# A change to a kernel

A Trainium2 kernel in Tile. Each change is traced through the code before it is run; then its result is given, and at the end why.

## The inputs

From the reference program:

~~~python
D_MODEL = 1024
BATCH = 1
SEQ = 512
DEPTH = 1
GRID_W = 64
HEAD_DIM = 64
A_HEADS = D_MODEL // (2 * HEAD_DIM)
A_KV_HEADS = A_HEADS // 4
A_WINDOW = 128
A_BLOCK = 128
B_HEADS = D_MODEL // (2 * HEAD_DIM)
B_KH_MAX = 8
B_KW = 16
D_FF = 4 * D_MODEL
EPS = 1e-6
A_WIDTH = A_HEADS * HEAD_DIM
A_KV_WIDTH = A_KV_HEADS * HEAD_DIM
B_WIDTH = B_HEADS * HEAD_DIM
IN_WIDTH = A_WIDTH + 2 * A_KV_WIDTH + 3 * B_WIDTH + 2 * D_MODEL
DEPTH_2 = 2
N_Q_HEADS = 8
N_KV_HEADS = 2
GQA_GROUP = N_Q_HEADS // N_KV_HEADS
ATTN_WIDTH = N_Q_HEADS * HEAD_DIM
KV_WIDTH = N_KV_HEADS * HEAD_DIM
N_CONV_GROUPS = 8
CONV_WIDTH = N_CONV_GROUPS * HEAD_DIM
MIX_WIDTH = ATTN_WIDTH + CONV_WIDTH
CONV_K = 3
WINDOW = 128
BLOCK = 128
D_FF_2 = 2816
NORM_EPS = 1e-6
Q_END = ATTN_WIDTH
K_END = Q_END + KV_WIDTH
V_END = K_END + KV_WIDTH
CB_END = V_END + CONV_WIDTH
CC_END = CB_END + CONV_WIDTH
CH_END = CC_END + CONV_WIDTH
IN_WIDTH_2 = CH_END
_drawn_inputs = setup_inputs
def setup_inputs(seed=0):
    out = dict(first_inputs(seed))
    for name, value in second_inputs(seed + 1).items():
        if name != "x":
            out[name + "_2"] = value
    return out
def setup_inputs(seed=0):
    import zlib
    import numpy as np
    out = dict(_drawn_inputs(seed))
    spreads = {}
    factors = {'norm_mix': 5.75,
     'b_gate': 21.407,
     'sink': 8.0,
     'rpb': 4.143,
     'attn_sink_2': 3.43,
     'norm_mlp': 6.297}
    for name, (base, spread) in spreads.items():
        noise = np.random.default_rng([zlib.crc32(name.encode()), seed]).standard_normal(out[name].shape)
        drawn = base * np.exp(spread * noise) if base else spread * noise
        out[name] = __import__('jax').numpy.asarray(drawn.astype(out[name].dtype))
    for name, factor in factors.items():
        out[name] = (out[name] * factor).astype(out[name].dtype)
    return out
~~~

## The kernel

This version passes the check below. Parts that the changes do not touch are left out, as marked.

~~~python
from contextlib import ExitStack
import numpy as np
import concourse.bass as bass
import concourse.tile as tile
from concourse import mybir
from concourse._compat import with_exitstack
F32 = mybir.dt.float32
F32R = mybir.dt.float32r
AF = mybir.ActivationFunctionType
ALU = mybir.AluOpType
PSUM = bass.MemoryType.PSUM
P = 128
S = 512
H = S // 2
D = 1024
KC = D // P
HD = 64
EPS = 1e-6
BIG = 1.0e30
QS = HD ** -0.5
UNIT = 1024
RAW_BUFS = 5
RING = 7
AHEAD = 5
TR_LAG = 2
VEC_NAMES = [("norm_mix", 0), ("norm_mlp", 0), ("norm_final", None),
             ("ffn1_norm_2", 0), ("ffn1_norm_2", 1), ("mix_norm_2", 0), ("mix_norm_2", 1),
             ("ffn2_norm_2", 0), ("ffn2_norm_2", 1), ("final_norm_2", None)]
VEC = {v: i for i, v in enumerate(VEC_NAMES)}
V_BG = 8 * len(VEC_NAMES)
V_CV = V_BG + 16
V_N = V_CV + 24
PRODUCTS = (1, 2, 6, 7, 5, 4, 3)
MIX1_HEAD = [("qa", 0), ("ka",), ("va",)]
FILL_AB = [("qa", 1), ("ga", 0), ("ga", 1), ("qa", 2), ("ga", 2), ("qa", 3), ("ga", 3), ("ga", 4),
# ... lines 36 to 38 left out
GB_ORDER = []
# ... lines 40 to 43 left out
FILL_C = [("q", 1), ("cc", 0), ("ch", 0), ("q", 2), ("cb", 0), ("cc", 1), ("q", 3), ("ch", 1), ("cb", 1)]
FILL_C += [(t, c) for c in (2, 3) for t in ("cc", "ch", "cb")]
def cut(sizes):
    ends = np.cumsum(sizes)
    return [list(range(e - n, e)) for e, n in zip(ends, sizes)]
SLICES1 = cut([4, 4, 6, 6, 6, 6])
SLICES2 = cut([4, 6, 6, 6])
def ffn_order(slices, pairs):
    steps = []
    first = pairs(slices[0])
    a, b = first[0], first[1]
    steps += [("P", a, 1), ("P", b, 1), ("P", a, 2), ("P", b, 2), ("norm", 0), ("P", a, 6), ("P", a, 7), ("norm", 1)]
    steps += [("P", a, p) for p in PRODUCTS[4:]] + [("P", b, p) for p in PRODUCTS[2:]]
    steps += [("P", p, k) for p in first[2:] for k in PRODUCTS]
    for s in range(1, len(slices)):
        ps = pairs(slices[s])
        atoms = [("D", s - 1, n, part) for n in range(KC) for part in range(2)]
        places, done = 3 * len(ps), 0
        for i, p in enumerate(ps):
            for j, group in enumerate(((1, 2), (6, 7), (5, 4))):
                steps += [("P", p, k) for k in group]
                upto = len(atoms) * (3 * i + j + 1) // places
                steps += atoms[done:upto]
                done = upto
            steps.append(("P", p, 3))
    s = len(slices) - 1
    for g in (range(0, 3), range(3, 6), range(6, 8)):
        steps += [("D", s, n, part) for part in range(2) for n in g]
    return steps
def pairs1(ms):
    return [ms[i] for i in range(0, len(ms), 2)]
def pairs2(ms):
    return list(ms)
def _two_heads(base, c):
    a = np.arange(HD)
    return np.concatenate([base + HD * c + a, base + HD * (c + 4) + a])
def _block(base, c):
    return base + P * c + np.arange(P)
def weight_plan():
# ... lines 83 to 85 left out
    items, blocks = [], {}
    def tile_(key, arr, layer, r, c, parts=(0, 1)):
        blocks[key] = (arr, layer, r, [c])
        items.extend((key, p) for p in parts)
    for key in MIX1_HEAD + FILL_AB + GB_ORDER:
# ... lines 91 to 98 left out
    for n in range(KC):
        tile_(("wo", n), "w_out", 0, rows, _block(0, n))
    def ffn(name, slices, pairs, ups, down, layer):
        for step in ffn_order(slices, pairs):
            if step[0] == "P":
                key = (name, "P", step[1])
                blocks[key] = (None, layer, rows, ups(step[1]))
                items.append((key, step[2]))
            elif step[0] == "D":
                key = (name, "D", step[1], step[2])
                blocks[key] = (down, layer, np.concatenate([_block(0, k) for k in slices[step[1]]]), [_block(0, step[2])])
                items.append((key, step[3]))
# ... lines 111 to 123 left out
    units, where = [], {}
    for key, _ in items:
        if key in where:
# ... lines 127 to 140 left out
    return items, blocks, units, where
def pair_unit(unit, blocks):
    return unit[0][0] in ("w_up", "ffn1_wg_2", "ffn1_wu_2", "ffn2_wg_2", "ffn2_wu_2")
def dist_a():
    d = np.abs(np.arange(P)[:, None] + P - np.arange(3 * P)[None, :]).astype(np.float32)
    return np.where(d <= 128, d, BIG).astype(np.float32)
def dist_c():
    d = np.arange(P)[:, None] + P - np.arange(2 * P)[None, :]
    return np.where((d >= 0) & (d < 128), d, BIG).astype(np.float32)
def mask_b():
    out = np.zeros((P, 2, 48), np.float32)
    for v, i in enumerate((0, 3)):
        c = np.arange(16) + 16 * i
        start = np.clip(c - 8, 0, 48)
        ca = np.arange(48) + 16 * (i - 1)
        ok = (ca[None] >= start[:, None]) & (ca[None] < start[:, None] + 16)
        out[:, v] = np.repeat(np.where(ok, 0.0, -BIG).astype(np.float32), 8, axis=0)
    return out.reshape(P, 2 * 48)
@with_exitstack
def two_blocks(ctx, tc, plan, xT, wstream, vecs, sinks, rpb_g, dists, masks, outT):
    nc = tc.nc
    items, blocks, units, where = plan
    cst = ctx.enter_context(tc.tile_pool(name="cst", bufs=1))
    raw_p = ctx.enter_context(tc.tile_pool(name="raw", bufs=RAW_BUFS))
    wt_p = ctx.enter_context(tc.tile_pool(name="wt", bufs=RING))
    ft_p = ctx.enter_context(tc.tile_pool(name="ft", bufs=5))
    at_p = ctx.enter_context(tc.tile_pool(name="at", bufs=3))
    sm_p = ctx.enter_context(tc.tile_pool(name="sm", bufs=3))
    acc_p = ctx.enter_context(tc.tile_pool(name="acc", bufs=3, space=PSUM))
    y_p = ctx.enter_context(tc.tile_pool(name="yp", bufs=1, space=PSUM))
    sp_p = ctx.enter_context(tc.tile_pool(name="sp", bufs=2, space=PSUM))
    ctx.enter_context(tc.manual_schedule())
    xt = cst.tile([P, KC, S], F32, name="xt")
    x = [xt[:, n, :] for n in range(KC)]
    slot = [cst.tile([P, S], F32R, name=f"r{n}") for n in range(50)]
    pth = cst.tile([P, 768], F32R, name="pth")
    ptl = cst.tile([P, 768], F32R, name="ptl")
    slot += [pth[:, :S], ptl[:, :S]]
    inv = cst.tile([P, S], F32, name="inv")
    inv2 = cst.tile([P, S], F32, name="inv2")
    vec = cst.tile([P, V_N], F32, name="vec")
    ident = cst.tile([P, P], F32, name="ident")
    ones = cst.tile([P, P], F32, name="ones")
    onec = cst.tile([P, 1], F32, name="onec")
    dummy = cst.tile([P, 1], F32, name="dummy")
    epst = cst.tile([P, 1], F32, name="epst")
    dst = cst.tile([P, 640], F32, name="dst")
    msk = cst.tile([P, 2, 48, 1], F32, name="msk")
    snk = cst.tile([P, 3, 8], F32, name="snk")
    nsnk = cst.tile([P, 3, 8], F32, name="nsnk")
    hbg = cst.tile([P, 16], F32, name="hbg")
    gfg = cst.tile([P, KC], F32, name="gfg")
    sqa = inv
    free = list(range(16, 52))
    def take(n, late=False):
        ids = [i for i in free if i >= 28] if late else list(free)
        got = ids[:n]
        assert len(got) == n, "no free slot"
        for i in got:
            free.remove(i)
        return got
    def give(ids):
        free.extend(ids)
        free.sort()
    def pair_of(ids):
        return slot[ids[0]], slot[ids[1]]
    xh = [slot[2 * n] for n in range(KC)]
    xl = [slot[2 * n + 1] for n in range(KC)]
    xop = list(zip(xh, xl))
    xs = []
    for i in range(4):
        s = slot[7 * i:7 * i + 7]
        lo, hi = slice(0, H), slice(H, S)
        xs.append({"b11": (s[0][:, lo], s[1][:, lo]), "t1": (s[0][:, hi], s[1][:, hi]),
                   "b21": (s[2][:, lo], s[3][:, lo]), "b22": (s[2][:, hi], s[3][:, hi]),
                   "t2": (s[4][:, lo], s[5][:, lo]), "t3": (s[4][:, hi], s[5][:, hi]),
                   "t4": (s[6][:, lo], s[6][:, hi]), "slots": s})
    st = {"unit": 0, "split": 0, "next": 0, "off": 0}
    raw, ready, live, sums_of, uses = {}, {}, set(), {}, {}
    for key, _ in items:
        for u, _ in where[key]:
            uses[u] = uses.get(u, 0) + 1
    def load_unit():
        u = st["unit"]
        if u >= len(units):
            return
        st["unit"] += 1
        w = sum(len(b[2]) for b in units[u])
        r = raw_p.tile([P, UNIT], F32, tag="raw", name=f"raw{u}")
        src = wstream[st["off"]: st["off"] + P * w].rearrange("(p f) -> p f", p=P)
        st["off"] += P * w
        nc.sync.dma_start(r[:, :w], src)
        raw[u] = r
    def parts_of(key, part):
        nk = len(blocks[key][2]) // P
        h = nk // 2
        return (0, h) if part == 0 else (h, nk)
    def split_item(idx):
        key, part = items[idx]
        h = wt_p.tile([P, S], F32R, tag="wh", name=f"wh{idx}")
        lo = wt_p.tile([P, S], F32R, tag="wl", name=f"wl{idx}")
        if blocks[key][0] is not None:
            (u, off), = where[key]
            k0, k1 = parts_of(key, part)
            src = raw[u][:, off + P * k0:off + P * k1]
        else:
            ra, rb = raw[where[key][0][0]], raw[where[key][1][0]]
            a11, a12, a21, a22 = ra[:, :S], ra[:, S:], rb[:, :S], rb[:, S:]
            new = sums_of.setdefault(key, {})
            def combine(name, p, q, op):
                new[name] = t = at_p.tile([P, 768], F32, tag="t", name=f"{name}_{idx}")[:, :S]
                nc.vector.tensor_tensor(t, p, q, op)
            if part == 6:
                combine("s1", a21, a22, ALU.add)
                combine("s2", new["s1"], a11, ALU.subtract)
            elif part == 7:
                combine("s3", a11, a21, ALU.subtract)
            elif part == 3:
                combine("s4", a12, new["s2"], ALU.subtract)
            src = {1: a11, 2: a12, 4: a22, 5: new.get("s1"), 6: new.get("s2"), 7: new.get("s3"), 3: new.get("s4")}[part]
        w = src.shape[1]
        nc.scalar.copy(h[:, :w], src)
        nc.vector.tensor_tensor(lo[:, :w], src, h[:, :w].bitcast(F32), ALU.subtract)
        ready[idx] = (h, lo)
        for u, _ in where[key]:
            uses[u] -= 1
            if uses[u] == 0:
                raw.pop(u)
                freed.append(u)
        while freed and min(freed) == st["oldest"]:
            freed.remove(st["oldest"])
            st["oldest"] += 1
            load_unit()
    freed = []
    st["oldest"] = 0
    def split_to(idx):
        oldest = min(live) if live else st["next"]
        idx = min(idx, oldest + RING - 1, len(items) - 1)
        while st["split"] <= idx:
            split_item(st["split"])
            st["split"] += 1
    def item(key, part, ahead=None):
        idx = st["next"]
        assert items[idx] == (key, part), (items[idx], (key, part))
        live.add(idx)
        split_to(idx + (AHEAD if ahead is None else ahead))
        st["next"] += 1
        return idx
    def done(idx):
        live.discard(idx)
        ready.pop(idx)
    class Tile:
        def __init__(self, key, opnd, pool=None):
            self.key, self.opnd, self.n, self.got = key, opnd, 0, {}
            pool, tag = pool or (acc_p, "acc")
            self.ps = pool.tile([P, S], F32, tag=tag, name="_".join(str(k) for k in key).replace("(", "").replace(")", ""))
        def fetch(self, part):
            self.got[part] = item(self.key, part)
        def mm(self, order):
            for kc in order:
                part = 0 if kc < parts_of(self.key, 0)[1] else 1
                for p in range(part + 1):
                    if p not in self.got:
                        self.fetch(p)
                h, lo = ready[self.got[part]]
                k0, k1 = parts_of(self.key, part)
                c = slice((kc - k0) * P, (kc - k0) * P + P)
                hx, lx = self.opnd[kc]
                self.n += 1
                end = self.n == len(self.opnd)
                nc.tensor.matmul(self.ps, h[:, c], hx, start=(self.n == 1), stop=False)
                nc.tensor.matmul(self.ps, h[:, c], lx, start=False, stop=False)
                nc.tensor.matmul(self.ps, lo[:, c], hx, start=False, stop=end)
            if self.n == len(self.opnd):
                for i in self.got.values():
                    done(i)
        def mm_part(self, part):
            k0, k1 = parts_of(self.key, part)
            self.mm(range(k0, k1))
    deferred, evacs = [], []
    def flush():
        todo, deferred[:] = deferred[:], []
        for f in todo:
            f()
    def evacuate():
        todo, evacs[:] = evacs[:], []
        for f in todo:
            f()
    def linear(key, opnd, evac):
        t = Tile(key, opnd)
        t.mm(range(len(opnd)))
        flush()
        evac(t.ps)
    def halves(key, opnd, evac):
        held = {}
        def one():
            held["t"] = Tile(key, opnd)
            held["t"].mm_part(0)
        def two():
            held["t"].mm_part(1)
            flush()
            evacuate()
            evacs.append(lambda: evac(held["t"].ps))
        return [one, two]
    def linear2(keys, opnd, evs, order, late, after=None):
        n_e = len(order) - late
        t0 = Tile(keys[0], opnd)
        t0.mm(order[:n_e])
        t1 = Tile(keys[1], opnd)
        t1.mm(order[:n_e])
        if n_e:
            t0.mm(order[n_e:])
            t1.mm(order[n_e:])
        else:
            for t in (t0, t1):
                t.fetch(0)
                t.fetch(1)
            for kc in order:
                t0.mm([kc])
                t1.mm([kc])
        if after:
            second = after()
            t2 = Tile(keys[2], opnd)
            t2.mm(order[:3])
            second()
            evs[0](t0.ps)
            evs[1](t1.ps)
            t2.mm(order[3:])
            evs[2](t2.ps)
        else:
            evs[0](t0.ps)
            evs[1](t1.ps)
    def ft(name):
        return ft_p.tile([P, S], F32, tag="ft", name=name)
    def big(tag, name):
        return at_p.tile([P, 768], F32, tag=tag, name=name)
    def split_act(src, hi, lo):
        nc.scalar.copy(hi, src)
        nc.vector.tensor_tensor(lo, src, hi.bitcast(F32), ALU.subtract)
    def bank(name, wide=False):
        t = sp_p.tile([P, 1024], F32, tag="sp", name=name)
        return t if wide else t[:, :512]
    def bank_y(name):
        return y_p.tile([P, 512], F32, tag="y", name=name)
    sums, xg = {}, {}
    def squares(n, acc, key, scale=None, adder=None, apart=False):
        sq = acc if n == 0 else ft(f"sq{key}{n}")
        if scale is None:
            nc.scalar.activation(sq, x[n], AF.Square)
        else:
            nc.scalar.activation(sq, x[n], AF.Square, scale=scale)
        def add():
            if n == KC - 1 and apart:
                sums[key] = (acc, sq)
                return
            sums[key] = (acc,)
            if n:
                (adder or nc.vector).tensor_tensor(acc, acc, sq, ALU.add)
        return add
    def prep(n, gcols, adder=None):
        g = gcols[:, n:n + 1]
        add = squares(n, sqa, "a", adder=adder)
        nc.scalar.activation(xh[n], x[n], AF.Copy, scale=g)
        nc.vector.scalar_tensor_tensor(xl[n], x[n], g, xh[n].bitcast(F32), ALU.mult, ALU.subtract)
        add()
    def prep_last(n, gcols):
        add = squares(n, sqa, "a", apart=True)
        nc.scalar.activation(x[n], x[n], AF.Copy, scale=gcols[:, n:n + 1])
        add()
    def prep_pairs(n, gcols, second=None):
        g = gcols[:, n:n + 1]
        d = xs[n % 4]
        s = d["slots"]
        lo, hi = slice(0, H), slice(H, S)
        if n < 4:
            t = big("bias" if n < 3 else "t", f"xg{n}")
            xg[n] = (t[:, 0:H], t[:, 2 * H:])
            nc.scalar.activation(t[:, H:2 * H], x[n][:, lo], AF.Copy, scale=g)
            nc.scalar.activation(t[:, 0:H], x[n][:, hi], AF.Copy, scale=g)
            nc.vector.tensor_tensor(t[:, 2 * H:], t[:, 0:H], t[:, H:2 * H], ALU.subtract)
            nc.scalar.copy(s[0], t[:, H:])
            nc.vector.tensor_tensor(s[1], t[:, H:], s[0].bitcast(F32), ALU.subtract)
            add = squares(n, sqa, "a", None if second is None else second[0][:, n:n + 1])
        else:
            b12, t1 = xg.pop(n - 4)
            b = ft(f"xg{n}")
            nc.scalar.activation(b, x[n], AF.Copy, scale=g)
            nc.scalar.copy(s[2], b)
            t = ft(f"t23_{n}")
            u = ft(f"t4_{n}")
            nc.vector.tensor_tensor(t[:, lo], b[:, hi], t1, ALU.subtract)
            nc.vector.tensor_tensor(t[:, hi], b[:, hi], b12, ALU.subtract)
            nc.vector.tensor_tensor(s[3], b, s[2].bitcast(F32), ALU.subtract)
            nc.scalar.copy(s[4], t)
            nc.vector.tensor_tensor(u[:, lo], b[:, lo], t[:, lo], ALU.subtract)
            add = squares(n, sqa, "a", None if second is None else second[0][:, n:n + 1])
            nc.vector.tensor_tensor(s[5], t, s[4].bitcast(F32), ALU.subtract)
            nc.scalar.copy(s[6][:, lo], u[:, lo])
            nc.vector.tensor_tensor(s[6][:, hi], u[:, lo], s[6][:, lo].bitcast(F32), ALU.subtract)
        add()
        if second is not None:
            squares(n, second[1], "f")()
    def var_of(vp, *keys):
        for m, key in enumerate(keys):
            two = sums.pop(key)
            for i in range(4):
                for j, acc in enumerate(two):
                    nc.tensor.matmul(vp[:, 4 * m + i:4 * m + i + 1], acc[:, P * i:P * i + P], onec,
                                     start=(j == 0), stop=(j == len(two) - 1))
        return vp
    def diagonal(v4):
        dg = ft("dg")
        nc.vector.tensor_tensor(dg.rearrange("p (i t) -> p i t", i=4), ident[:, None, :].to_broadcast([P, 4, P]),
                                v4[:, :, None].to_broadcast([P, 4, P]), ALU.mult)
        return dg
    def spread(dg, sp):
        nc.tensor.matmul(sp, ones, dg, start=True, stop=True)
        return sp
    def make_inv(new_bank=bank, copy=True):
        vp = var_of(new_bank("varp"), "a")
        v4 = sm_p.tile([P, 4], F32, tag="v4", name="v4")
        nc.scalar.activation(v4, vp[:, 0:4], AF.Sqrt, bias=epst)
        nc.vector.reciprocal(v4, v4)
        dg = diagonal(v4)
        def second():
            sp = spread(dg, new_bank("spread"))
            if copy:
                nc.scalar.copy(inv, sp)
            return sp
        return second
    def preload(func):
        nc.scalar.activation(dummy, epst, func)
    def vcols(key):
        o = 8 * VEC[key]
        return vec[:, o:o + 8]
    def make_attention(kind, q, k, v, y, bias_of, sink_idx, band):
        def keys(i):
            return [i + b for b in band if 0 <= i + b < 4]
        state = {}
        def qk(s):
            c, i = divmod(s, 4)
            ks = keys(i)
            n = P * len(ks)
            sp = bank(f"s{kind}{s}", True).rearrange("p (g k) -> p g k", g=2)
            qh, ql = q(c)
            kh, kl = k(c)
# ... lines 487 to 492 left out
            bt = bias_of(c, i)
            t = big("t", f"t{kind}{s}").rearrange("p (g k) -> p g k", g=2)
            mx = sm_p.tile([P, 8], F32, tag="mx", name=f"mx{kind}{s}")
            for g in range(2):
                nc.vector.tensor_tensor_reduce(
                    out=t[:, g, :n], in0=sp[:, g, :n], in1=bt[:, g, :n], scale=1.0, scalar=-3.0e38,
                    op0=ALU.add, op1=ALU.max, accum_out=mx[:, g:g + 1])
            nm = mx[:, 2:4]
            if sink_idx is None:
                nc.vector.tensor_scalar(nm, mx[:, 0:2], -1.0, None, ALU.mult)
            else:
                sv = snk[:, sink_idx, :].rearrange("p (g c) -> p c g", g=2)[:, c, :]
                nsv = nsnk[:, sink_idx, :].rearrange("p (g c) -> p c g", g=2)[:, c, :]
                nc.vector.scalar_tensor_tensor(nm, mx[:, 0:2], -1.0, nsv, ALU.mult, ALU.min)
                nc.vector.tensor_tensor(mx[:, 4:6], nm, sv, ALU.add)
            state[s] = (t, mx, n, ks)
        def soft(s):
            t, mx, n, ks = state[s]
            if sink_idx is not None:
                nc.scalar.activation(mx[:, 6:8], mx[:, 4:6], AF.Exp)
            den = sm_p.tile([P, 4], F32, tag="den", name=f"den{kind}{s}")
            for g in range(2):
                nc.scalar.activation(t[:, g, :n], t[:, g, :n], AF.Exp, bias=mx[:, 2 + g:3 + g],
                                     accum_out=den[:, g:g + 1])
            def rest():
                if sink_idx is not None:
                    nc.vector.tensor_tensor(den[:, 0:2], den[:, 0:2], mx[:, 6:8], ALU.add)
                nc.vector.reciprocal(den[:, 2:4], den[:, 0:2])
                for g in range(2):
                    nc.vector.tensor_scalar(t[:, g, :n], t[:, g, :n], den[:, 2 + g:3 + g], None, ALU.mult)
            return rest
        def tr(s):
            t, mx, n, ks = state[s]
            pp = bank(f"pt{kind}{s}", True)
            pv = pp.rearrange("p (j g q) -> p j g q", g=2, q=P)
            for j in range(len(ks)):
                for g in range(2):
                    nc.tensor.transpose(pv[:, j, g, :], t[:, g, P * j:P * j + P], ident)
            w = 256 * len(ks)
            split_act(pp[:, :w], pth[:, :w], ptl[:, :w])
            state[s] = ks
# ... lines 534 to 554 left out
    def run_attention(steps, fillers, needs, head=1):
        n = len(steps)
        slots = n + TR_LAG + 1
        hold = [50, 51]
        assert all(i in free for i in hold)
# ... lines 560 to 563 left out
        def fill():
            if not parts:
                key, c, make = queue.pop(0)
                fs = make()
                parts.extend((key if i == len(fs) - 1 else None, c / len(fs), f) for i, f in enumerate(fs))
            key, c, f = parts.pop(0)
            cost[0] += c
            f()
            have.add(key)
        def fill_to(share, slack):
            while (queue or parts) and cost[0] < total * share - slack:
                fill()
        for _ in range(2 * head):
# ... lines 577 to 601 left out
        give(hold)
    def scaled(ps, name, scale=1.0):
        t = ft(name)
        if scale == 1.0:
            nc.vector.tensor_tensor(t, ps, inv, ALU.mult)
        else:
            nc.vector.scalar_tensor_tensor(t, ps, scale, inv, ALU.mult, ALU.mult)
        return t
    def scaled_by_columns(ps, name, scale=1.0):
        t = ft(name)
        nc.vector.scalar_tensor_tensor(
            t.rearrange("p (c r) -> p r c", r=8), ps.rearrange("p (r c) -> p r c", r=8), scale,
            inv.rearrange("p (r c) -> p r c", r=8), ALU.mult, ALU.mult)
        return t
    def ev_split(ids, scale=1.0, turn=scaled):
        def f(ps):
            split_act(turn(ps, "evs", scale), slot[ids[0]], slot[ids[1]])
        return f
    def ev_v(ids, turn=scaled):
        def f(ps):
            t = turn(ps, "evv")
            def to_tokens():
                vp = bank("vtr")
                for j in range(4):
                    nc.tensor.transpose(vp[:, P * j:P * j + P], t[:, P * j:P * j + P], ident)
                split_act(vp, slot[ids[0]], slot[ids[1]])
            deferred.append(to_tokens)
        return f
    def y_plain(ids, frees, when_done=None):
        def f(c, ip, yp):
            if c not in ids:
                ids[c] = take(2, late=True)
            hi, lo = pair_of(ids[c])
            cs = slice(256 * ip, 256 * ip + 256)
            for g in range(2):
                r = slice(HD * g, HD * g + HD)
                src = yp[r, :, g, :]
                nc.scalar.copy(hi[r, cs].rearrange("p (a q) -> p a q", a=2), src)
                nc.vector.tensor_tensor(lo[r, cs].rearrange("p (a q) -> p a q", a=2), src,
                                        hi[r, cs].rearrange("p (a q) -> p a q", a=2).bitcast(F32), ALU.subtract)
            if ip == 1:
                give(frees(c))
                if c == 3 and when_done is not None:
                    when_done.append(True)
        return f
    def ev_res(n, scale, prepare):
        def f(ps):
            nc.vector.scalar_tensor_tensor(x[n], ps, scale, x[n], ALU.mult, ALU.add)
            if prepare:
                prepare(n)
        return f
# ... lines 653 to 660 left out
    for _ in range(RAW_BUFS - 2):
# ... lines 662 to 686 left out
    def ev_ga(n):
        def f(ps):
            nc.scalar.activation(mg[n], scaled(ps, "evg"), AF.Tanh, scale=0.5, bias=hbg[:, n:n + 1])
        return f
    def ev_pa(n):
        def f(ps):
            nc.vector.scalar_tensor_tensor(mg[n], mg[n], 1.0, ps, ALU.add, ALU.mult)
        return f
    gbt = {}
    def ev_gb(n):
        def f(ps):
            gbt[n] = t = scaled(ps, f"gb{n}")
            nc.scalar.activation(t, t, AF.Tanh, scale=0.5, bias=hbg[:, 8 + n:9 + n])
        return f
# ... lines 701 to 716 left out
    def alibi(kind, d0, w):
        def f(c, i):
            if (kind, c) not in bias_cache:
                bt = big("bias", f"al{kind}{c}").rearrange("p (g k) -> p g k", g=2)
                for g in range(2):
                    nc.vector.tensor_scalar(bt[:, g, :w], dst[:, d0:d0 + w], -(2.0 ** -(c + 4 * g + 1)), None, ALU.mult)
                bias_cache[(kind, c)] = bt
            bt = bias_cache[(kind, c)]
            return bt[:, :, P:] if i == 0 else bt
        return f
    def ids_pair(ids):
        return lambda c: pair_of(ids[c])
    def rpb_load(c, v):
        bt = big("bias", f"bb{c}{v}").rearrange("p (g k) -> p g k", g=2)
        nc.gpsimd.dma_start(bt, rpb_g[c, v % 2].rearrange("p (g n) -> p g n", g=2))
        bias_cache[(c, v)] = bt
    def rpb_bias(c, i):
        v = (0, 1, 1, 2)[i]
        if (c, v) not in bias_cache:
            rpb_load(c, v)
        bt = bias_cache[(c, v)]
        lo, hi = (P, 384) if i == 0 else (0, 256) if i == 3 else (0, 384)
        if v != 1:
            for g in range(2):
                w = bt[:, g, lo:hi].rearrange("p (c r) -> p c r", r=8)
                nc.vector.tensor_tensor(w, w, msk[:, v // 2, lo // 8:hi // 8, :].to_broadcast([P, (hi - lo) // 8, 8]), ALU.add)
        if i != 2:
            nv = (c, v + 1) if v < 2 else (c + 1, 0)
            if nv[0] < 4 and nv not in bias_cache:
                rpb_load(*nv)
        return bt[:, :, P:] if i == 0 else bt
    f_a = make_attention("a", ids_pair(qa), lambda c: pair_of(ka), lambda c: pair_of(va),
                         y_plain(ya, lambda c: qa[c] + (ka + va if c == 3 else []), ya_done),
                         alibi("a", 0, 384), 0, (-1, 0, 1))
    f_b = make_attention("b", ids_pair(qb), ids_pair(kb), ids_pair(vb),
                         y_plain(yb, lambda c: qb[c] + kb[c] + vb[c]), rpb_bias, None, (-1, 0, 1))
    def needs_ab(s):
        c = s % 16 // 4
        if s < 16:
            return [("qa", c)] if c else []
        return [("qb", c), ("kb", c), ("vb", c)]
    run_attention([(*f_a, s) for s in range(16)] + [(*f_b, s) for s in range(16)],
                  [fill(k) for k in FILL_AB], needs_ab)
    ybop = [pair_of(yb[k]) for k in range(4)]
    give([i for c in range(4) for i in ya[c]])
    mo = [take(2, late=True) for _ in range(KC)]
    def ev_pb(n):
        def f(ps):
            t = gbt.pop(n)
            nc.vector.scalar_tensor_tensor(
                t.rearrange("p (r c) -> p r c", r=8), t.rearrange("p (r c) -> p r c", r=8), 1.0,
                ps.rearrange("p (c r) -> p r c", r=8), ALU.add, ALU.mult)
            nc.vector.tensor_tensor(t, mg[n], t, ALU.add)
            nc.gpsimd.dma_start(x[n], xv[:, n, :])
            split_act(t, slot[mo[n][0]], slot[mo[n][1]])
        return f
    for key in GB_ORDER:
# ... lines 774 to 777 left out
    give([i for c in range(4) for i in yb[c]])
    def out_linear(prefix, op, order, scale, prepare):
        keys = [prefix + ("wo", n) for n in range(KC)]
        linear2(keys[:2], op, [ev_res(0, scale, prepare), ev_res(1, scale, prepare)], order, 1)
        for n in range(2, KC):
            linear(keys[n], op, ev_res(n, scale, prepare))
        preload(AF.Sqrt)
    out_linear((), [pair_of(i) for i in mo], ar, 0.5, lambda n: prep_pairs(n, vcols(("norm_mlp", 0))))
    for i in mo:
        give(i)
    A_OF = {1: "b11", 2: "b21", 6: "t2", 7: "t3", 5: "t1", 4: "t4", 3: "b22"}
    def feed_forward(name, slices, pairs, start, finish, scale, prepare):
        held, tiles, hid = {}, {}, {}
        norm = {}
        lo, hi = slice(0, H), slice(H, S)
        def product(m, p):
            key = (name, "P", m)
            if p == 1:
                held[m] = {"X": acc_p.tile([P, S], F32, tag="acc", name=f"X{m}"), "g": ft(f"g{m}"), "u": ft(f"u{m}")}
                yz = sp_p.tile([P, 1024], F32, tag="sp", name=f"YZ{m}")
                held[m]["Y"], held[m]["Z"] = yz[:, 0:H], yz[:, S:S + H]
            d = held[m]
            out = d["Y"] if p == 2 else d["Z"] if p in (7, 4) else d["X"][:, :H]
            idx = item(key, p)
            h, l = ready[idx]
            for k in range(4):
                hx, lx = xs[k][A_OF[p]]
                c = slice(P * k, P * k + P)
                first = k == 0 and p in (1, 2, 7)
                skip = p not in (1, 2, 7)
                nc.tensor.matmul(out, h[:, c], hx, start=first, stop=False, skip_group_check=skip)
                nc.tensor.matmul(out, h[:, c], lx, start=False, stop=False, skip_group_check=skip)
                nc.tensor.matmul(out, l[:, c], hx, start=False, stop=(k == 3), skip_group_check=skip)
            done(idx)
            g, u = d["g"], d["u"]
            if p == 1:
                nc.scalar.copy(g[:, lo], out)
            elif p == 2:
                nc.vector.tensor_tensor(g[:, lo], out, g[:, lo], ALU.add)
            elif p == 6:
                nc.scalar.copy(u[:, lo], out)
            elif p == 7:
                nc.scalar.copy(u[:, hi], out)
            elif p == 5:
                nc.scalar.copy(g[:, hi], out)
                nc.vector.tensor_tensor(u[:, hi], u[:, hi], g[:, hi], ALU.add)
            elif p == 4:
                nc.vector.tensor_tensor(u[:, lo], out, u[:, lo], ALU.add)
            else:
                finish(m, g, u, out, hid)
                held.pop(m)
        def down(s, n, part):
            last = s == len(slices) - 1
            if part == 0:
                tiles[n] = Tile((name, "D", s, n), [pair_of(hid[m]) for m in slices[s]], None if last else (y_p, "y"))
            tiles[n].mm_part(part)
            if part == 1:
                if last and n == 0:
                    preload(AF.Sqrt)
                ev_res(n, scale, prepare if last else None)(tiles.pop(n).ps)
                if n == KC - 1:
                    for m in slices[s]:
                        give(hid.pop(m))
        for step in ffn_order(slices, pairs):
            if step[0] == "P":
                product(*step[1:])
                flush()
            elif step[0] == "D":
                down(*step[1:])
            elif step[1] == 0:
                norm["second"] = start()
            else:
                norm["second"]()
    def finish_relu(m, g, u, c12, hid):
        lo, hi = slice(0, H), slice(H, S)
        nc.vector.scalar_tensor_tensor(g[:, hi], c12, 0.0, inv[:, hi], ALU.max, ALU.mult)
        nc.vector.scalar_tensor_tensor(g[:, lo], g[:, lo], 0.0, inv[:, lo], ALU.max, ALU.mult)
        nc.vector.scalar_tensor_tensor(u, u, 0.0, inv, ALU.max, ALU.mult)
        for k, t in ((m, g), (m + 1, u)):
            hid[k] = take(2, late=True)
            nc.scalar.activation(t, t, AF.Square)
            split_act(t, *pair_of(hid[k]))
    def finish_silu(m, g, u, c12, hid):
        lo, hi = slice(0, H), slice(H, S)
        nc.vector.tensor_tensor(g[:, hi], c12, inv[:, hi], ALU.mult)
        nc.vector.tensor_tensor(g[:, lo], g[:, lo], inv[:, lo], ALU.mult)
        nc.scalar.activation(g, g, AF.Silu)
        nc.vector.tensor_tensor(u, u, inv, ALU.mult)
        hid[m] = take(2, late=True)
        nc.vector.tensor_tensor(u, u, g, ALU.mult)
        split_act(u, *pair_of(hid[m]))
    gf = vcols(("norm_final", None))
    sqf = big("t", "sqf")[:, :S]
    feed_forward("mlp", SLICES1, pairs1, lambda: make_inv(bank_y), finish_relu, 1.0,
                 lambda n: prep_pairs(n, gfg, (gf, sqf)))
    def boundary_inv():
        vp = var_of(bank_y("varp"), "a", "f")
        v4 = sm_p.tile([P, 4], F32, tag="v4", name="v4")
        f4 = sm_p.tile([P, 4], F32, tag="f4", name="f4")
        nc.vector.tensor_scalar(v4, vp[:, 4:8], EPS, EPS, ALU.add, ALU.mult)
        nc.vector.tensor_tensor(v4, v4, vp[:, 0:4], ALU.add)
        nc.scalar.activation(v4, v4, AF.Sqrt)
        nc.vector.reciprocal(v4, v4)
        dg = diagonal(v4)
        nc.scalar.activation(f4, vp[:, 4:8], AF.Sqrt, bias=epst)
        def second():
            nc.scalar.copy(inv, spread(dg, bank_y("spread")))
            nc.vector.reciprocal(f4, f4)
            dg2 = diagonal(f4)
            def residual():
                invf = big("bias", "invf")[:, :S]
                nc.scalar.copy(invf, spread(dg2, bank_y("invf")))
                for n in range(KC):
                    nc.vector.scalar_tensor_tensor(x[n], x[n], gf[:, n:n + 1], invf, ALU.mult, ALU.mult)
            deferred.append(residual)
        return second
    def mix2(l):
        qs, ys, tmp = {0: take(2)}, {}, {}
        ks, vs = take(2), take(2)
        linear2([(l,) + k for k in MIX2_HEAD], xop, [ev_split(qs[0], QS), ev_split(ks), ev_v(vs)], ar, 1, make_inv)
        cs = [take(2, late=True) for _ in range(4)]
        nc.vector.tensor_tensor(inv2, inv, inv, ALU.mult)
        def tap(j, c):
            o = V_CV + 12 * l + 4 * j + c
            return vec[:, o:o + 1]
        def ev_conv(kind, c):
            def f(ps):
                if kind == "cc":
                    tmp["cc"] = u = ft("cc")
                    nc.vector.tensor_tensor(u, ps, inv2, ALU.mult)
                elif kind == "ch":
                    u = tmp["cc"]
                    nc.vector.tensor_tensor(u, u, ps, ALU.mult)
                    tmp["y"] = yv = ft("cy")
                    nc.scalar.activation(yv, u, AF.Copy, scale=tap(2, c))
                    nc.vector.scalar_tensor_tensor(yv[:, 1:], u[:, :S - 1], tap(1, c), yv[:, 1:], ALU.mult, ALU.add)
                    nc.vector.scalar_tensor_tensor(yv[:, 2:], u[:, :S - 2], tap(0, c), yv[:, 2:], ALU.mult, ALU.add)
                else:
                    b = scaled(ps, "cb")
                    nc.vector.tensor_tensor(b, b, tmp["y"], ALU.mult)
                    split_act(b, *pair_of(cs[c]))
            return f
        def fl(key):
            def make():
                if key[0] == "q":
                    qs[key[1]] = take(2)
                    return halves((l,) + key, xop, ev_split(qs[key[1]], QS))
                return halves((l,) + key, xop, ev_conv(*key))
            return (key, 1.0, make)
        f_c = make_attention(f"c{l}", ids_pair(qs), lambda c: pair_of(ks), lambda c: pair_of(vs),
                             y_plain(ys, lambda c: qs[c] + (ks + vs if c == 3 else [])),
                             alibi(f"c{l}", 384, 256), 1 + l, (-1, 0))
        run_attention([(*f_c, s) for s in range(16)], [fl(k) for k in FILL_C],
                      lambda s: [("q", s // 4)] if s >= 4 else [])
        both = [ys[c] for c in range(4)] + cs
        out_linear((l,), [pair_of(i) for i in both], [4, 5, 6, 7, 0, 1, 2, 3], 1.0,
                   lambda n: prep_pairs(n, vcols(("ffn2_norm_2", l))))
        for i in both:
            give(i)
    for l in range(2):
        feed_forward((l, "ffn1"), SLICES2, pairs2, (lambda: make_inv(bank_y)) if l else boundary_inv, finish_silu, 0.5,
                     lambda n: prep(n, vcols(("mix_norm_2", l))))
        mix2(l)
        feed_forward((l, "ffn2"), SLICES2, pairs2, lambda: make_inv(bank_y), finish_silu, 0.5,
                     (lambda n: prep_last(n, vcols(("final_norm_2", None)))) if l else
                     (lambda n: prep_pairs(n, vcols(("ffn1_norm_2", 1)))))
    last = make_inv(copy=False)()
    for n in range(KC):
        nc.vector.tensor_tensor(x[n], x[n], last, ALU.mult)
        (nc.sync if n % 2 else nc.scalar).dma_start(outT[P * n:P * n + P, :], x[n])
    assert st["next"] == len(items)
def kernel(**inputs):
# ... lines 950 to 989 left out
    args = [nc.dram_tensor(n, a.shape, mybir.dt.from_np(a.dtype), kind="ExternalInput").ap() for n, a in arrays.items()]
    out = nc.dram_tensor("out", (D, S), F32, kind="ExternalOutput").ap()
# ... lines 992 to 996 left out
~~~

## The check

Each version is built for the chip and then run in the instruction-level simulator with its race detector on. The run must end, and the outputs must be finite and agree with the reference within bounds. A version can fail by a data race, a semaphore race, a deadlock, NaN or inf, wrong values, a read of memory that it has not written, or a refusal by the build. The simulator fills memory that was never written with NaN and refuses most reads of bytes that still belong to an earlier tile. Tile gives a tile its slot at its first write; tiles of one tag take their slots in the order in which the code first writes them, while other ready work may be reordered; a deadlock over slots is found when the kernel is built.

## Change 1, to the kernel above

~~~diff
--- before.py
+++ after.py
@@ -216,7 +216,7 @@
                    "t2": (s[4][:, lo], s[5][:, lo]), "t3": (s[4][:, hi], s[5][:, hi]),
                    "t4": (s[6][:, lo], s[6][:, hi]), "slots": s})
     st = {"unit": 0, "split": 0, "next": 0, "off": 0}
-    raw, ready, live, sums_of, uses = {}, {}, set(), {}, {}
+    raw, ready, live, sums_of, uses, combined = {}, {}, set(), {}, {}, set()
     for key, _ in items:
         for u, _ in where[key]:
             uses[u] = uses.get(u, 0) + 1
@@ -235,8 +235,23 @@
         nk = len(blocks[key][2]) // P
         h = nk // 2
         return (0, h) if part == 0 else (h, nk)
+    def combine(idx):
+        if idx >= len(items) or idx in combined:
+            return
+        combined.add(idx)
+        key, part = items[idx]
+        if blocks[key][0] is None and part in (6, 7, 3):
+            ra, rb = raw[where[key][0][0]], raw[where[key][1][0]]
+            a11, a12, a21, a22 = ra[:, :S], ra[:, S:], rb[:, :S], rb[:, S:]
+            new = sums_of.setdefault(key, {})
+            for name, p, q, op in {6: (("s1", a21, a22, ALU.add), ("s2", "s1", a11, ALU.subtract)),
+                                   7: (("s3", a21, a11, ALU.subtract),), 3: (("s4", a12, "s2", ALU.subtract),)}[part]:
+                new[name] = t = big("t", f"{name}_{idx}")[:, :S]
+                p, q = (new[v] if isinstance(v, str) else v for v in (p, q))
+                nc.vector.tensor_tensor(t, p, q, op)
     def split_item(idx):
         key, part = items[idx]
+        combine(idx)
         h = wt_p.tile([P, S], F32R, tag="wh", name=f"wh{idx}")
         lo = wt_p.tile([P, S], F32R, tag="wl", name=f"wl{idx}")
         if blocks[key][0] is not None:
@@ -245,21 +260,13 @@
             src = raw[u][:, off + P * k0:off + P * k1]
         else:
             ra, rb = raw[where[key][0][0]], raw[where[key][1][0]]
-            a11, a12, a21, a22 = ra[:, :S], ra[:, S:], rb[:, :S], rb[:, S:]
-            new = sums_of.setdefault(key, {})
-            def combine(name, p, q, op):
-                new[name] = t = at_p.tile([P, 768], F32, tag="t", name=f"{name}_{idx}")[:, :S]
-                nc.vector.tensor_tensor(t, p, q, op)
-            if part == 6:
-                combine("s1", a21, a22, ALU.add)
-                combine("s2", new["s1"], a11, ALU.subtract)
-            elif part == 7:
-                combine("s3", a11, a21, ALU.subtract)
-            elif part == 3:
-                combine("s4", a12, new["s2"], ALU.subtract)
-            src = {1: a11, 2: a12, 4: a22, 5: new.get("s1"), 6: new.get("s2"), 7: new.get("s3"), 3: new.get("s4")}[part]
+            new = sums_of.get(key, {})
+            src = {1: ra[:, :S], 2: ra[:, S:], 4: rb[:, S:]}.get(part)
+            if src is None:
+                src = new[{5: "s1", 6: "s2", 7: "s3", 3: "s4"}[part]]
         w = src.shape[1]
         nc.scalar.copy(h[:, :w], src)
+        combine(idx + 1)
         nc.vector.tensor_tensor(lo[:, :w], src, h[:, :w].bitcast(F32), ALU.subtract)
         ready[idx] = (h, lo)
         for u, _ in where[key]:
@@ -289,6 +296,13 @@
     def done(idx):
         live.discard(idx)
         ready.pop(idx)
+    class hid_of:
+        def __init__(self, hid, ms):
+            self.hid, self.ms = hid, ms
+        def __len__(self):
+            return len(self.ms)
+        def __getitem__(self, k):
+            return pair_of(self.hid[self.ms[k]])
     class Tile:
         def __init__(self, key, opnd, pool=None):
             self.key, self.opnd, self.n, self.got = key, opnd, 0, {}
@@ -383,7 +397,7 @@
     def bank_y(name):
         return y_p.tile([P, 512], F32, tag="y", name=name)
     sums, xg = {}, {}
-    def squares(n, acc, key, scale=None, adder=None, apart=False):
+    def squares(n, acc, key, scale=None, adder=None, apart=False, out=None):
         sq = acc if n == 0 else ft(f"sq{key}{n}")
         if scale is None:
             nc.scalar.activation(sq, x[n], AF.Square)
@@ -393,9 +407,9 @@
             if n == KC - 1 and apart:
                 sums[key] = (acc, sq)
                 return
-            sums[key] = (acc,)
+            sums[key] = (acc if out is None else out,)
             if n:
-                (adder or nc.vector).tensor_tensor(acc, acc, sq, ALU.add)
+                (adder or nc.vector).tensor_tensor(sums[key][0], acc, sq, ALU.add)
         return add
     def prep(n, gcols, adder=None):
         g = gcols[:, n:n + 1]
@@ -413,33 +427,33 @@
         s = d["slots"]
         lo, hi = slice(0, H), slice(H, S)
         if n < 4:
-            t = big("bias" if n < 3 else "t", f"xg{n}")
-            xg[n] = (t[:, 0:H], t[:, 2 * H:])
-            nc.scalar.activation(t[:, H:2 * H], x[n][:, lo], AF.Copy, scale=g)
-            nc.scalar.activation(t[:, 0:H], x[n][:, hi], AF.Copy, scale=g)
-            nc.vector.tensor_tensor(t[:, 2 * H:], t[:, 0:H], t[:, H:2 * H], ALU.subtract)
-            nc.scalar.copy(s[0], t[:, H:])
-            nc.vector.tensor_tensor(s[1], t[:, H:], s[0].bitcast(F32), ALU.subtract)
-            add = squares(n, sqa, "a", None if second is None else second[0][:, n:n + 1])
+            t = big("bias", f"xg{n}")[:, :S] if n < 3 else inv2
+            xg[n] = t[:, hi]
+            nc.scalar.activation(t[:, lo], x[n][:, lo], AF.Copy, scale=g)
+            nc.vector.scalar_tensor_tensor(t[:, hi], x[n][:, hi], g, t[:, lo], ALU.mult, ALU.subtract)
+            add = squares(n, sqa, "a", None if second is None else second[:, n:n + 1])
+            nc.scalar.copy(s[0], t)
+            nc.vector.tensor_tensor(s[1], t, s[0].bitcast(F32), ALU.subtract)
         else:
-            b12, t1 = xg.pop(n - 4)
             b = ft(f"xg{n}")
+            t = ft(f"t23_{n}")
+            u = ft(f"t4_{n}")
             nc.scalar.activation(b, x[n], AF.Copy, scale=g)
             nc.scalar.copy(s[2], b)
-            t = ft(f"t23_{n}")
-            u = ft(f"t4_{n}")
-            nc.vector.tensor_tensor(t[:, lo], b[:, hi], t1, ALU.subtract)
-            nc.vector.tensor_tensor(t[:, hi], b[:, hi], b12, ALU.subtract)
+            nc.vector.tensor_tensor(t[:, lo], b[:, hi], xg.pop(n - 4), ALU.subtract)
+            nc.vector.scalar_tensor_tensor(t[:, hi], x[n - 4][:, hi], gcols[:, n - 4:n - 3], b[:, hi], ALU.mult, ALU.subtract)
             nc.vector.tensor_tensor(s[3], b, s[2].bitcast(F32), ALU.subtract)
             nc.scalar.copy(s[4], t)
             nc.vector.tensor_tensor(u[:, lo], b[:, lo], t[:, lo], ALU.subtract)
-            add = squares(n, sqa, "a", None if second is None else second[0][:, n:n + 1])
+            add = squares(n, sqa, "a", None if second is None else second[:, n:n + 1])
             nc.vector.tensor_tensor(s[5], t, s[4].bitcast(F32), ALU.subtract)
             nc.scalar.copy(s[6][:, lo], u[:, lo])
             nc.vector.tensor_tensor(s[6][:, hi], u[:, lo], s[6][:, lo].bitcast(F32), ALU.subtract)
         add()
         if second is not None:
-            squares(n, second[1], "f")()
+            if n == 0:
+                sums["fp"] = bank_y("sqf")
+            squares(n, sums["fp"], "f", out=ft("sqf") if n == KC - 1 else None)()
     def var_of(vp, *keys):
         for m, key in enumerate(keys):
             two = sums.pop(key)
@@ -788,7 +802,7 @@
     A_OF = {1: "b11", 2: "b21", 6: "t2", 7: "t3", 5: "t1", 4: "t4", 3: "b22"}
     def feed_forward(name, slices, pairs, start, finish, scale, prepare):
         held, tiles, hid = {}, {}, {}
-        norm = {}
+        norm, later = {}, []
         lo, hi = slice(0, H), slice(H, S)
         def product(m, p):
             key = (name, "P", m)
@@ -798,7 +812,7 @@
                 held[m]["Y"], held[m]["Z"] = yz[:, 0:H], yz[:, S:S + H]
             d = held[m]
             out = d["Y"] if p == 2 else d["Z"] if p in (7, 4) else d["X"][:, :H]
-            idx = item(key, p)
+            idx = item(key, p, 0)
             h, l = ready[idx]
             for k in range(4):
                 hx, lx = xs[k][A_OF[p]]
@@ -824,12 +838,14 @@
             elif p == 4:
                 nc.vector.tensor_tensor(u[:, lo], out, u[:, lo], ALU.add)
             else:
-                finish(m, g, u, out, hid)
+                later.extend(finish(m, g, u, out, hid))
                 held.pop(m)
         def down(s, n, part):
             last = s == len(slices) - 1
+            while part == 1 and not set(slices[s]) <= set(hid):
+                later.pop(0)()
             if part == 0:
-                tiles[n] = Tile((name, "D", s, n), [pair_of(hid[m]) for m in slices[s]], None if last else (y_p, "y"))
+                tiles[n] = Tile((name, "D", s, n), hid_of(hid, slices[s]), None if last else (y_p, "y"))
             tiles[n].mm_part(part)
             if part == 1:
                 if last and n == 0:
@@ -840,10 +856,17 @@
                         give(hid.pop(m))
         for step in ffn_order(slices, pairs):
             if step[0] == "P":
+                todo = later[:1]
+                del later[:1]
                 product(*step[1:])
+                for f in todo:
+                    f()
+                split_to(st["next"] - 1 + AHEAD)
                 flush()
             elif step[0] == "D":
                 down(*step[1:])
+                if later:
+                    later.pop(0)()
             elif step[1] == 0:
                 norm["second"] = start()
             else:
@@ -853,23 +876,24 @@
         nc.vector.scalar_tensor_tensor(g[:, hi], c12, 0.0, inv[:, hi], ALU.max, ALU.mult)
         nc.vector.scalar_tensor_tensor(g[:, lo], g[:, lo], 0.0, inv[:, lo], ALU.max, ALU.mult)
         nc.vector.scalar_tensor_tensor(u, u, 0.0, inv, ALU.max, ALU.mult)
-        for k, t in ((m, g), (m + 1, u)):
+        nc.scalar.activation(g, g, AF.Square)
+        nc.scalar.activation(u, u, AF.Square)
+        def split(k, t):
             hid[k] = take(2, late=True)
-            nc.scalar.activation(t, t, AF.Square)
             split_act(t, *pair_of(hid[k]))
+        return [lambda: split(m, g), lambda: split(m + 1, u)]
     def finish_silu(m, g, u, c12, hid):
         lo, hi = slice(0, H), slice(H, S)
         nc.vector.tensor_tensor(g[:, hi], c12, inv[:, hi], ALU.mult)
         nc.vector.tensor_tensor(g[:, lo], g[:, lo], inv[:, lo], ALU.mult)
-        nc.scalar.activation(g, g, AF.Silu)
         nc.vector.tensor_tensor(u, u, inv, ALU.mult)
-        hid[m] = take(2, late=True)
-        nc.vector.tensor_tensor(u, u, g, ALU.mult)
-        split_act(u, *pair_of(hid[m]))
+        def split():
+            hid[m] = take(2, late=True)
+            split_act(u, *pair_of(hid[m]))
+        return [lambda: nc.scalar.activation(g, g, AF.Silu), lambda: nc.vector.tensor_tensor(u, u, g, ALU.mult), split]
     gf = vcols(("norm_final", None))
-    sqf = big("t", "sqf")[:, :S]
     feed_forward("mlp", SLICES1, pairs1, lambda: make_inv(bank_y), finish_relu, 1.0,
-                 lambda n: prep_pairs(n, gfg, (gf, sqf)))
+                 lambda n: prep_pairs(n, gfg, gf))
     def boundary_inv():
         vp = var_of(bank_y("varp"), "a", "f")
         v4 = sm_p.tile([P, 4], F32, tag="v4", name="v4")
~~~

### Trace

1. The diff, hunk by hunk.
- `combined` set: Python bookkeeping only.
- `combine(idx)`: moves the `s1`..`s4` sums (tag `t`, pool `at`, 3 slots, VectorE) out of `split_item`; `s3` becomes `a21 - a11`.
- `split_item`: calls `combine(idx)` first and `combine(idx + 1)` between the ScalarE copy and the VectorE subtract.
- `hid_of`: looks up `hid` when the matmul is traced.
- `squares`: gains `out`, the destination of the add.
- `prep_pairs`: the n<4 tile is `[b11 | t1]` in tag `bias` or `inv2`; `t3` is rebuilt from `x[n - 4]` with its operands exchanged; the "f" sum moves to PSUM tag `y` (1 slot) and ends in `ft("sqf")` (tag `ft`, 5 slots).
- `product`: `item(key, p, 0)`; `finish` returns closures into `later`.
- `down` and the step loop: drain `later`, call `split_to` after the product.
- `finish_relu`, `finish_silu`: the splits, Silu and the multiply are deferred; `sqf` leaves tag `t`.

2. Do the signs of product 7 still agree? Before: `s3 = a11 - a21` and `t3 = b[:, hi] - b12`, that is b22 − b12. After: `("s3", a21, a11, ALU.subtract)`, and `scalar_tensor_tensor(t[:, hi], x[n - 4][:, hi], gcols[:, n - 4:n - 3], b[:, hi], ALU.mult, ALU.subtract)`. `prep` uses this form for `x*g - xh`, so it gives b12 − b22. `A_OF[7]` is `"t3"`, and both factors are negated, so the product keeps its value. No other product reads `s3` or `t3`.

3. Is the n<4 layout right? `t[:, lo] = x_lo*g` is b11 and `t[:, hi] = x_hi*g - t[:, lo]` is b12 − b11 = t1. `xs` maps `"b11"` to `s[0][:, lo]` and `"t1"` to `s[0][:, hi]`, which `nc.scalar.copy(s[0], t)` fills in that order. `xg[n] = t[:, hi]` is t1, and `t[:, lo] = b[:, hi] - xg.pop(n - 4)` is t2 as before. For n=4 the gain column is `0:1`; for n=7 it is `3:4`, matching `x[3]`.

4. Is `x[n - 4]` still the value that was prepared? `ev_res(n - 4)` wrote it in this same pass, since n rises 0..7 both in `out_linear` and in the last slice. Its next writer is `residual` or the `ev_res` of the next feed-forward, both traced after `prep_pairs(7)`.

5. Does `inv2` lose a needed value? `mix2` writes `inv2 = inv*inv` and reads it in `ev_conv("cc")`, a filler of `run_attention`; `prep_pairs(3)` runs later, in `out_linear`. The next `mix2` rewrites `inv2` before its own read. Both halves are written at n=3 before the copy to `s[0]` and the read at n=7. The lines of `run_attention` and of block 1 that might name `inv2` are partly left out.

6. Can `combine(idx + 1)` miss a raw unit? It touches `raw` only for parts 6, 7, 3 of a pair key. Parts 1 and 2 of that key were split earlier and indexed both units, and `raw.pop(u)` waits for `uses[u] == 0`, which needs part 3 itself. The guard `idx >= len(items)` covers the last item.

7. Does tag `t` overflow its 3 slots? Steady order is 1, 2, 6, 7, 5, 4, 3.
- The item before 6 writes s1, s2 (2 live).
- Split 6 writes s3 (3 live); the third slot held the previous s4, whose last read came earlier in the code.
- Split 7 ends s3, split 5 ends s1, and the item before 3 writes s4 and ends s2.
- Slice 0 runs a1, b1, a2, b2, a6, a7, a5, a4, a3, b6. Split a3 writes s1b, s2b beside s4a (3 live). s4a ends in the same call, before split b6 writes s3b.
- At the boundary, the last `wo` item looks 5 ahead to a6, so s1a, s2a, s3a fill the tag before `prep_pairs(7)`. `xg3` and `sqf` have left tag `t`, so no fourth tile asks for a slot there. `out_linear` has 16 items, so the look-ahead does not reach a6 during attention.

8. The PSUM sum. At n=0 ScalarE writes Square into `bank_y("sqf")` in fp32. For n=1..6 VectorE runs `tensor_tensor(acc, acc, sq)`, with one PSUM input and one SBUF input. The Trainium skill, PSUM — Partial Sum Buffer, allows fp32 writes from both engines and limits a VectorE instruction to one PSUM tensor input, which holds here. At n=7 `sums[key] = (out,)` is the SBUF tile, so `var_of` gives TensorE an SBUF operand. The single `y` slot is free at n=0, because `None if last else (y_p, "y")` sends last-slice tiles to `acc`. The next `y` tile, `varp`, comes after the n=7 add. Its matmuls carry `start=(j == 0)` with one term each, so they overwrite the leftover sums.

9. Tag `ft`, 5 slots. At n=7: b, t, u, `sqa7`, `sqf7` make 5. `sqf` is first written by the final add, after every VectorE read of b, t, u and `sqa7` has been traced. In the next feed-forward `sqf`, g_a, g_b and `dg` make 4, and `var_of` ends `sqf`. At norm 1, g_a, g_b, u_a and `dg2` make 4. In steady state g_m, u_m, g_{m+1} make 3; with Silu the multiply at part 2 ends g_m before u_{m+1} is written at part 6. For relu both splits are issued by part 2.

10. Is `hid` filled before `hid_of` reads it?
- SLICES1, s=1: 6 places, `16*1//6 = 2` atoms after P1, P2, which drained both relu splits.
- SLICES1, s=2: 9 places, one atom after P2, with the same drain.
- SLICES2: 18 places, `16//18 = 0`, then `32//18 = 1` atom after P7; the three closures ran at P1, P2, P6.
- Last slice: part 0 reads k=0..2 of 6, while the pending ids are k=4, 5 (relu) or k=5 (silu). The three part-0 steps pop up to three closures, and the `while` in `down` guards part 1.

`later` is therefore empty before the first `prepare`. The deferred closures do not read `inv`, so `squares(0)` may overwrite it through `sqa`. `c12` is read at once in `finish`, so bank X is not held longer.

11. Late slots 28..51 are 24, enough for two slices of 6 pairs. The `give` for slice s−1 sits at its D n=7 part 1, inside slice s. The takes only move later, and the last take of slice s precedes the first take of slice s+1, so the peak stays at 24 or below.

12. Weight ring. `item(key, p, 0)` needs `ready[idx]`, bounded by `oldest + RING - 1`. The longest gap with an open D part 0 is D0, P5, P4, P3, P1, P2, a distance of 5, inside 6. The trailing `split_to(st["next"] - 1 + AHEAD)` reaches idx+5 as before, after the matmuls that free slot idx. No explicit waits were removed; Tile derives them from tile accesses. SBUF and PSUM pools keep their sizes.

13. Weighing. No step produced a fault. The riskiest new accesses are the early `combine(idx + 1)`, which fills tag `t` to exactly 3, and the paired sign change. The first is closed by `big("bias", ...) if n < 3 else inv2` together with the removal of `sqf = big("t", "sqf")`. The second is closed by `("s3", a21, a11, ALU.subtract)` against the exchanged `t3`. The remaining doubt lies in the lines left out. The version is expected to pass.

Verdict before the run: it passes the check (chance of passing: 82 in 100).

### Result

The version passed the check.

## Why change 1 passed

A near version deadlocked:

~~~text
DeadlockException: Deadlock detected!
Tile raw58_3720 (needed by I-3721, InstDMACopy from kernel.py::232) is waiting for a slot of tag 'raw' of pool 'raw' (bufs=5); all of that tag's slots are held by raw53_3331, raw54_3341, raw55_3386, raw56_3431, raw57_3483.
Tile s3_121_3604 (needed by I-3605, InstTensorTensor from kernel.py::251) is waiting for a slot of tag 't' of pool 'at' (bufs=3); all of that tag's slots are held by s1_120_3584, s2_120_3586, xg3_3417.
If the tiles on a line above must be live at the same time, raise bufs= for their tag or give some of them another tag.
  line 1017, in kernel: with tile.TileContext(nc) as tc:
~~~

From that version to this one (the hunks that bear on the fault; 4 others are left out):

~~~diff
--- before.py
+++ after.py
@@ -428,25 +428,23 @@
         lo, hi = slice(0, H), slice(H, S)
         if n < 4:
-            t = big("bias" if n < 3 else "t", f"xg{n}")
-            xg[n] = (t[:, 0:H], t[:, 2 * H:])
-            nc.scalar.activation(t[:, H:2 * H], x[n][:, lo], AF.Copy, scale=g)
-            nc.scalar.activation(t[:, 0:H], x[n][:, hi], AF.Copy, scale=g)
-            nc.vector.tensor_tensor(t[:, 2 * H:], t[:, 0:H], t[:, H:2 * H], ALU.subtract)
-            nc.scalar.copy(s[0], t[:, H:])
-            nc.vector.tensor_tensor(s[1], t[:, H:], s[0].bitcast(F32), ALU.subtract)
-            add = squares(n, sqa, "a", None if second is None else second[0][:, n:n + 1])
+            t = big("bias", f"xg{n}")[:, :S] if n < 3 else inv2
+            xg[n] = t[:, hi]
+            nc.scalar.activation(t[:, lo], x[n][:, lo], AF.Copy, scale=g)
+            nc.vector.scalar_tensor_tensor(t[:, hi], x[n][:, hi], g, t[:, lo], ALU.mult, ALU.subtract)
+            add = squares(n, sqa, "a", None if second is None else second[:, n:n + 1])
+            nc.scalar.copy(s[0], t)
+            nc.vector.tensor_tensor(s[1], t, s[0].bitcast(F32), ALU.subtract)
         else:
-            b12, t1 = xg.pop(n - 4)
             b = ft(f"xg{n}")
+            t = ft(f"t23_{n}")
+            u = ft(f"t4_{n}")
             nc.scalar.activation(b, x[n], AF.Copy, scale=g)
             nc.scalar.copy(s[2], b)
-            t = ft(f"t23_{n}")
-            u = ft(f"t4_{n}")
-            nc.vector.tensor_tensor(t[:, lo], b[:, hi], t1, ALU.subtract)
-            nc.vector.tensor_tensor(t[:, hi], b[:, hi], b12, ALU.subtract)
+            nc.vector.tensor_tensor(t[:, lo], b[:, hi], xg.pop(n - 4), ALU.subtract)
+            nc.vector.scalar_tensor_tensor(t[:, hi], x[n - 4][:, hi], gcols[:, n - 4:n - 3], b[:, hi], ALU.mult, ALU.subtract)
             nc.vector.tensor_tensor(s[3], b, s[2].bitcast(F32), ALU.subtract)
             nc.scalar.copy(s[4], t)
             nc.vector.tensor_tensor(u[:, lo], b[:, lo], t[:, lo], ALU.subtract)
-            add = squares(n, sqa, "a", None if second is None else second[0][:, n:n + 1])
+            add = squares(n, sqa, "a", None if second is None else second[:, n:n + 1])
             nc.vector.tensor_tensor(s[5], t, s[4].bitcast(F32), ALU.subtract)
             nc.scalar.copy(s[6][:, lo], u[:, lo])
@@ -893,7 +893,6 @@
         return [lambda: nc.scalar.activation(g, g, AF.Silu), lambda: nc.vector.tensor_tensor(u, u, g, ALU.mult), split]
     gf = vcols(("norm_final", None))
-    sqf = big("t", "sqf")[:, :S]
     feed_forward("mlp", SLICES1, pairs1, lambda: make_inv(bank_y), finish_relu, 1.0,
-                 lambda n: prep_pairs(n, gfg, (gf, sqf)))
+                 lambda n: prep_pairs(n, gfg, gf))
     def boundary_inv():
         vp = var_of(bank_y("varp"), "a", "f")
~~~

The tight place is tag `t` of pool `at` (`bufs=3`) at the end of `out_linear`. The deciding rule is stated in the message: tiles of one tag that are live together cannot outnumber `bufs`.

The last `wo` item splits 5 ahead, up to part 6 of the first pair. With `combine(idx + 1)`, `s1` and `s2` are written one split early, and `s3` is written inside the split of part 6. All three precede `prep_pairs(7)` in the code. The line `t = big("bias", f"xg{n}")[:, :S] if n < 3 else inv2` keeps `xg3` out of the tag, so three tiles meet three slots.

The near version kept `big("bias" if n < 3 else "t", f"xg{n}")`. Its message shows `s3_121_3604` waiting on `s1_120_3584`, `s2_120_3586` and `xg3_3417`. `xg3` is last read in `prep_pairs(7)`, on VectorE after the blocked `s3`, and `tc.manual_schedule()` likely holds that order. The `raw58_3720` line is likely a consequence. The kernel before the change had `xg3` in `t` too, but formed `s3` only in the split of part 7, so this point held `s1`, `s2` and `xg3`.

Removing `sqf = big("t", "sqf")` takes a second long-lived tile out of the tag after the `mlp` block. No run shows that this was needed: the message does not name `sqf`, and the kernel before the change already traced `s1`, `s2` and `s3` ahead of the last read of `sqf` in `var_of` and passed. The simulator pass settles nothing about the chip.

The trace in hindsight. Step 7 decided it; the near message names the same boundary.

Step 12 is false in "D0, P5, P4, P3, P1, P2, a distance of 5". `ffn_order` never yields that run for 6, 9 or 18 places. The longest is part 0, P3, P1, P2, part 1: 3 to the last product, 4 to part 1, still inside 6.

Step 9 is false in "`sqf`, g_a, g_b and `dg` make 4". `dg` depends on `var_of`, which ends `sqf`, so the count is 3.

Step 5 rested on left-out lines for `inv2`, and step 11 for the 24 late slots being free. The pass settles both doubts for the check.

To carry over. When a change moves the first write of a pooled tile one item earlier in a look-ahead, recount the live tiles of that tag at each phase boundary the look-ahead crosses, including long-lived tiles of the previous phase, against `bufs`.
